# A change to a kernel

A Trainium2 kernel in raw Bass. Each change is traced through the code before it is run; then its result is given, and at the end why.

## The inputs

From the reference program:

~~~python
D_MODEL = 1024
BATCH = 1
SEQ = 512
DEPTH = 1
DEC_BATCH = 8
DEC_SEQ = 8
PAST_LEN = 1024
PAGE_SIZE = 128
SSM_WIDTH = D_MODEL // 2
SSM_GROUP = 16
SSM_GROUPS = SSM_WIDTH // SSM_GROUP
SSM_STATE = 64
N_HEADS = 8
N_KV_HEADS = 2
Q_PER_KV = N_HEADS // N_KV_HEADS
HEAD_DIM = 64
ATTN_WIDTH = N_HEADS * HEAD_DIM
KV_WIDTH = N_KV_HEADS * HEAD_DIM
WINDOW = 128
ROPE_DIM = HEAD_DIM // 4
ROPE_THETA = 500000.0
SPLITS = [SSM_WIDTH, SSM_WIDTH + ATTN_WIDTH, SSM_WIDTH + ATTN_WIDTH + KV_WIDTH,
          SSM_WIDTH + ATTN_WIDTH + 2 * KV_WIDTH, SSM_WIDTH + ATTN_WIDTH + 2 * KV_WIDTH + D_MODEL]
IN_WIDTH = SSM_WIDTH + ATTN_WIDTH + 2 * KV_WIDTH + 2 * D_MODEL
PEER_HEADS = 8
PEER_KEYS = 128
PEER_EXPERTS = PEER_KEYS * PEER_KEYS
PEER_KEY_DIM = 128
PEER_HALF = PEER_KEY_DIM // 2
PEER_TOPK = 16
PEER_BLOCK = 128
ALPHA = (2.0 * DEPTH) ** 0.25
BETA = (8.0 * DEPTH) ** -0.25
LN_EPS = 1e-5
NEG_INF = -1e30
kernel_name = "hybrid_s5_swa_peer_deepnorm_step"
~~~

The reference program's inputs, by name, type and shape:

~~~text
x_prompt: float32 [1, 512, 1024]
x_sample: float32 [8, 8, 1024]
cache_k_win: float32 [1, 8, 128, 2, 64]
cache_v_win: float32 [1, 8, 128, 2, 64]
state_ssm_re: float32 [1, 8, 32, 64]
state_ssm_im: float32 [1, 8, 32, 64]
w_in: float32 [1, 1024, 3328]
b_in: float32 [1, 3328]
ssm_a_re: float32 [1, 32, 64]
ssm_a_im: float32 [1, 32, 64]
ssm_log_dt: float32 [1, 32]
ssm_b_re: float32 [1, 32, 64, 16]
ssm_b_im: float32 [1, 32, 64, 16]
ssm_c_re: float32 [1, 32, 16, 64]
ssm_c_im: float32 [1, 32, 16, 64]
ssm_d: float32 [1, 512]
w_glu: float32 [1, 512, 2048]
b_glu: float32 [1, 2048]
attn_sinks: float32 [1, 8]
w_attn_up: float32 [1, 512, 1024]
w_out: float32 [1, 1024, 1024]
ln1_g: float32 [1, 1024]
ln1_b: float32 [1, 1024]
peer_wq: float32 [1, 1024, 1024]
peer_k1: float32 [1, 8, 128, 64]
peer_k2: float32 [1, 8, 128, 64]
peer_u: float32 [1, 16384, 1024]
peer_v: float32 [1, 16384, 1024]
ln2_g: float32 [1, 1024]
ln2_b: float32 [1, 1024]
~~~

## The kernel

This version passes the check below. Parts that the changes do not touch are left out, as marked.

~~~python
import math
from contextlib import ExitStack
import numpy as np
import concourse.bass as bass
from concourse import mybir
F32, U32 = mybir.dt.float32, mybir.dt.uint32
ALU, ACT = mybir.AluOpType, mybir.ActivationFunctionType
AX = mybir.AxisListType.X
DM, SEQ, NSEQ, STEP, PAST = 1024, 512, 8, 8, 1024
SSM, G, GC, NS = 512, 32, 16, 64
NH, NKV, HD, WIN, ROPE = 8, 2, 64, 128, 16
HP = NH // NKV
NE, KEYS, TOPK, HALF = 16384, 128, 16, 64
TOK = NSEQ * STEP + SEQ
CH = TOK // STEP
GP = G // 2
KT = DM // 128
ALPHA, EPS, NEG = 2.0 ** 0.25, 1e-5, -1e30
TILES = [(0, 64)] + [(64 + 128 * j, 128) for j in range(4)]
GROUPS = [[1, 0], [2, 3, 4]]
COLS = [(0, 192), (192, 384)]
# ... lines 22 to 40 stand in the diff
          ("sinkp", NH), ("sinks", NKV), ("iota", TOPK), ("bqkv", 768)]
SM, _c = {}, 0
for _n, _w in _SMALL:
    SM[_n] = (_c, _c + _w)
    _c += _w
# ... lines 46 to 51 stand in the diff
         ("s", 0, 1), ("gates", 0, 4), ("gates", 0, 5), ("pv", 0, 1), ("gates", 0, 6), ("gates", 0, 7), ("y", 0), ("y", 1), ("ht",)]
    s += [("merge", 0, m) for m in range(8)]
# ... lines 54 to 62 stand in the diff
        mix.append([("pv", j, kv)] + ([("s", *parts[n + 1])] if n + 1 < len(parts) else []))
    for m in range(8):
# ... lines 65 to 103 stand in the diff
        return [(("u", c, m), "A", [("u", m)]) for c in range(2) for m in range(4)]
    if k in ("ut", "uc"):
# ... lines 106 to 132 left out
    if k == "xt":
        return [(("xt", a[0], hf), "A", []) for hf in range(2)]
    if k == "wq":
# ... lines 136 to 142 stand in the diff
    if k == "g":
        return [(("g", *a), "A", [])]
    if k == "tr":
        return [(("tr", *a), "A", [("du", a[0])])]
    if k == "h":
        return [(("h", *a), "A", [])]
    if k == "v":
        sums = [(("va", t, hf), "D", []) for t in DENSE for hf in range(2)] if a[0] == 0 else []
        return sums + [(("v", *a), None, [("dv", a[0])])]
    if k == "fold_sum":
        return [(("po", 0, hf), "D", []) for hf in range(2)]
    return []
class Plan:
    def __init__(self):
        self.items = schedule()
        self.filled, self.drained, self.before, self.bank = {}, {}, {}, {}
        self.passed, self.index, self.pieces, self.stream, self.last_use = {}, {}, [], [], {}
        scores = self.items.index(("sc", ORDER[0], 0))
        scores_read = 0
        last, n, counts, turn, hot_turn, kinds = {}, 0, {"D": 0, "A": 0, "S": 0}, 0, 0, {}
        for at, item in enumerate(self.items):
            kinds[item[0]] = kinds.get(item[0], 0) + 1
            self.index[item] = kinds[item[0]]
            for key, who, pieces in item_jobs(item):
# ... lines 167 to 173 stand in the diff
                    bank = None
# ... lines 175 to 186 stand in the diff
                    self.drained[key] = who, counts[who]
                    self.before[key] = last.get(bank)
                    last[bank] = self.drained[key]
# ... lines 190 to 196 left out
                scores_read += 2
            self.passed[item] = (n, counts["D"], counts["A"], scores_read)
# ... lines 199 to 205 stand in the diff
        def sb(name, shape, dt=F32):
            return ctx.enter_context(nc.sbuf_tensor(name, shape, dt))
        def sem(name):
            return ctx.enter_context(nc.semaphore(name))
        wring = sb("wring", [128, PIECES, 1024])
        small = sb("small", [128, SMC])
        xT = sb("xT", [128, KT, TOK])
        hgT = sb("hgT", [128, 4, TOK])
# ... lines 214 to 229 left out
        def view(at, *dims):
            v = R[:, at:at + math.prod(dims)]
            if len(dims) == 2:
                v = v.rearrange("p (a b) -> p a b", a=dims[0])
            if len(dims) == 3:
                v = v.rearrange("p (a b c) -> p a b c", a=dims[0], b=dims[1])
            if len(dims) == 4:
                v = v.rearrange("p (a b c d) -> p a b c d", a=dims[0], b=dims[1], c=dims[2])
            return v
        ident = s("ident")
# ... lines 240 to 252 left out
        early = hgT[:, :, :].rearrange("p a b -> p (a b)")
# ... lines 254 to 261 left out
        sg = view(11008, 2, 8, 192)
        gateg = [view(2304, 2, 1, 192), view(23936, 2, 3, 384)]
# ... lines 264 to 271 stand in the diff
            return q2P0[:, h, :] if t else hgT[:, h // 2, 64 * (h % 2):64 * (h % 2) + 64]
        ln1, ln2 = view(11008, 2, DM), view(18176, 2, DM)
        x1 = [view(a, DM) for a in (0, 1024, 15104, 16128, 17152)]
        ring_u = [view(5888 + 1024 * i, DM) for i in range(U_RING)]
        ring_v = [view(a, DM) for a in (9984, 20224, 21248, 22272)] + [small[:, SM["h0"][0]:SM["h0"][0] + DM]]
        low_hot = [disc[:, 512 * i:512 * i + 512].rearrange("p (a b) -> p a b", a=HOTS) for i in range(2)]
        high_hot = [view(11776 + 512 * i, HOTS, 128) for i in range(2)]
        turned = [xT[:, 3 * i:3 * i + 3, 0:128] for i in range(2)]
# ... lines 280 to 287 stand in the diff
        eq = view(13056, NH * TOPK // 2, TOPK)
        acc = view(14080, DM)
        scr = view(2048, 256)
        v16, i16f = view(2304, 2, NH, TOPK), view(2560, 2, NH, TOPK)
        top = view(2816, NH, TOPK)
        posf, ef = view(2944, 2, NH * TOPK), view(3200, 2, NH * TOPK)
        gts, gtf = view(3456, 2, 128), view(3712, 64)
        hdot, hact, aact = view(3776, 2, 128), view(4032, 2, 128), view(4288, 2, 128)
        i16 = view(4544, 2, NH, TOPK).bitcast(U32)
        pos = view(4800, NH, TOPK).bitcast(U32)
        pos2 = view(4928, 2, NH * TOPK).bitcast(U32)
        idx, idxf = view(5184, 2, 128).bitcast(U32), view(5440, 64).bitcast(U32)
        bank = [ctx.enter_context(nc.psum_tensor(f"bank{i}", [128, 512], F32)) for i in range(8)]
        filled = sem("bank_filled")
        drained = {"D": sem("bank_drained_by_vector"), "A": sem("bank_drained_by_scalar"), "S": sem("scores_read_by_vector")}
        w_here = [sem(f"weights_in_slot{i}") for i in range(PIECES)]
        small_in, xT_in, caches_in, x_in, ln_in = (sem(n) for n in ("small_in", "xT_in", "caches_in", "x_in", "ln_in"))
        tables_in = sem("ssm_parameters_in")
        xT2_in, x2_in, ln2_in = sem("xT2_in"), sem("x2_in"), sem("ln2_in")
        vstep, astep, pstep = sem("vector_step"), sem("scalar_step"), sem("gpsimd_step")
        tables_ready = sem("ssm_tables_ready")
        toep_zero = sem("toeplitz_zeroed")
        kernel_ready = sem("impulse_response_ready")
        toep_in = sem("toeplitz_placed")
        states_ready, later_states = sem("chunk_states_ready"), sem("later_chunk_states_ready")
        roped = sem("rotary_done")
        scored = sem("scores_masked")
        expd_s = sem("exponentials_ready")
        probs = sem("probabilities_ready")
        sig = sem("gates_ready")
        merged = sem("merged_part_ready")
# ... lines 319 to 321 left out
        idx_s = sem("expert_indices_ready")
# ... lines 323 to 327 left out
        g_u = [sem(f"u_rows_in{i}") for i in range(len(ring_u))]
        g_v = [sem(f"v_rows_in{i}") for i in range(len(ring_v))]
        dots, v_used, v_used_d = sem("u_dot_done"), sem("v_rows_used"), sem("v_rows_used_by_vector")
        act_s, a_s, diag_s = sem("gelu_ready"), sem("activation_ready"), sem("diagonal_ready")
        y_s, y_out = sem("y_tile_ready"), sem("y_stored")
        kv_out, ssm_out, win_out = sem("kv_stored"), sem("ssm_stored"), sem("cached_window_stored")
        block = ctx.enter_context(nc.Block())
        def wait_item(eng, item):
            f, d, a, sc = plan.passed[item]
            eng.wait_ge(filled, f)
            eng.wait_ge(drained["D"], d)
            eng.wait_ge(drained["A"], a)
            if sc:
# ... lines 341 to 356 stand in the diff
            eng.dma_start(gates[g % 2].rearrange("p b c t -> p b (c t)"),
                          gates_out[:, :, GROUP * g:GROUP * g + GROUP, :].rearrange("b p c t -> p b (c t)")).then_inc(g_in[g % 2], 16)
        @block.sync
        def _(sp):
            xv = io["xT"].rearrange("(k p) n -> p k n", p=128)
            sp.dma_start(xT[:, :, 0:192], xv[:, :, 0:192]).then_inc(xT_in, 16)
# ... lines 363 to 370 stand in the diff
                    for t in GROUPS[1]:
                        t0, tn = TILES[t]
# ... lines 373 to 382 stand in the diff
                    load_gates(sp, 1)
                if p[0] == "du" and p[1] >= 2 * GROUP - 3 and (p[1] + 3) % GROUP == 0 and p[1] + 3 < CHUNKS:
                    g = (p[1] + 3) // GROUP
                    sp.wait_ge(dense_s, GROUP * (g - 1))
                    load_gates(sp, g)
        @block.gpsimd
        def _(pool):
            nc.gpsimd.memset(Tm[:, :, :], 0.0).then_inc(toep_zero, 1)
            for c, o in (("ckn", "kws"), ("cvn", "vws")):
                pool.dma_start(io[o][:, 0:WIN - STEP, :], io[c][:, STEP:WIN, :]).then_inc(win_out, 16)
            wait_item(pool, ("ut",))
            pool.dma_start(kc, io["kcT"]).then_inc(caches_in, 16)
# ... lines 395 to 423 left out
            nc.gpsimd.tensor_tensor(st1, st1, st2, ALU.add).then_inc(pstep, 1)
            pool.wait_ge(pstep, steps + 4)
            nc.gpsimd.tensor_tensor(fin[:, :, :, 1:1 + NSEQ], st1, Wst[:, :, :, 0:NSEQ], ALU.add).then_inc(later_states, 1)
            pool.wait_ge(later_states, 2)
            pool.dma_start(io["ssm"], fin[:, :, :, :].rearrange("p a b c -> p (a b c)")).then_inc(ssm_out, 16)
            for t in GROUPS[0]:
                t0, tn = TILES[t]
                pool.dma_start(x1[t][0:tn, :], io["x"][t0:t0 + tn, :]).then_inc(x_in, 16)
            wait_item(pool, ("merge", 0, 7))
# ... lines 433 to 455 stand in the diff
                                        bass.IndirectOffsetOnAxis(ind[:, k:k + 1], 0)).then_inc(g_v[q % V_RING], 16)
            for q in range(U_RING):
# ... lines 458 to 466 left out
        def _(pe):
            def enter(key):
                if plan.before[key]:
                    who, n = plan.before[key]
                    pe.wait_ge(drained[who], n)
                return bank[plan.bank[key]]
            def after(key):
# ... lines 474 to 482 stand in the diff
                    pe.wait_ge(xT2_in if c else xT_in, 16)
                    for m in range(4):
# ... lines 485 to 680 left out
            def do_sc(t, i):
# ... lines 682 to 685 left out
                for side in range(2):
                    rows = slice(64 * side, 64 * side + 64)
                    b = enter(("sc", t, side, i))
                    for h in range(4):
                        last = mm(b[0:tn, 128 * h:128 * h + 128], q2T(t, 4 * i + h)[rows], k12[rows, 4 * i + h, :],
                                  start=True, stop=True)
# ... lines 692 to 709 stand in the diff
                last.then_inc(filled, 1)
            def do_g(t, i):
                n = DENSE.index(t) * (128 // HOTS) + i
                pe.wait_ge(low_s, n + 1)
                pe.wait_ge(high_s, HOTS * (n + 1))
# ... lines 715 to 724 left out
                last.then_inc(filled, 1)
            def do_h(c):
# ... lines 727 to 733 stand in the diff
                pe.wait_ge(dense_s, c + 1)
                for j, t in enumerate(DENSE):
                    for hf in range(2):
                        b = enter(("va", t, hf)) if c == 0 else bank[2 * j + hf]
# ... lines 738 to 751 stand in the diff
        @block.vector
        def _(dve):
            V = nc.vector
            steps = [0]
            def step(ins):
                steps[0] += 1
                ins.then_inc(vstep, 1)
                dve.wait_ge(vstep, steps[0])
            def drain(key, ins):
                who, n = plan.drained[key]
                ins.then_inc(drained[who], 1)
                dve.wait_ge(drained[who], n)
# ... lines 764 to 944 left out
            def do_merge(g, m):
# ... lines 946 to 949 left out
                gt, q = gateg[g][:, m % 2, :, :], partg[g]
# ... lines 951 to 972 left out
            def do_wo(t):
# ... lines 974 to 976 left out
                for hf in range(2):
                    b = full(("wo", t, hf))
                    half = slice(512 * hf, 512 * hf + 512)
                    drain(("wo", t, hf), V.scalar_tensor_tensor(out=x1[t][0:tn, half], in0=x1[t][0:tn, half], scalar=ALPHA,
                                                                in1=b[0:tn, :], op0=ALU.mult, op1=ALU.add))
# ... lines 982 to 986 left out
                    drain(("wq", g, h), V.tensor_copy(q2B[h], b[:, 0:COLS[g][1]]))
            def top_keys(t, h):
                tn = TILES[t][1]
                for side in range(2):
                    b = full(("sc", t, side, h // 4))
                    sc = b[0:tn, 128 * (h % 4):128 * (h % 4) + 128]
                    va, vb = v16[0:tn, side, h, 0:8], v16[0:tn, side, h, 8:16]
# ... lines 994 to 998 left out
                    drain(("sc", t, side, h // 4), ins) if h % 4 == 3 else step(ins)
# ... lines 1000 to 1007 left out
                step(V.match_replace(out=rest, in_to_replace=top[0:tn, h, 0:8], in_values=cd, imm_value=-3.0e38))
# ... lines 1009 to 1022 stand in the diff
                step(V.tensor_scalar(pos2[0:tn, 0, half], p64, 4, None, ALU.logical_shift_right))
# ... lines 1024 to 1026 left out
                for side in range(2):
# ... lines 1028 to 1031 left out
                                         [tn, NH // 2, TOPK, TOPK]), ALU.mult))
                    step(V.tensor_reduce(ef[0:tn, side, half], eq[0:tn], AX, ALU.add))
# ... lines 1034 to 1040 stand in the diff
                step(V.reciprocal(rs, sm))
                V.tensor_tensor(gt, gt, rs.unsqueeze(2).broadcast_to([tn, NH // 2, TOPK]), ALU.mult).then_inc(idx_s, 1)
                dve.wait_ge(idx_s, 2 * n + part + 1)
            def do_top(t, h):
# ... lines 1045 to 1065 stand in the diff
                if q % STEP_SLOTS == GATE_LAG % STEP_SLOTS and 0 <= q - GATE_LAG < NQ:
                    gated((q - GATE_LAG) // STEP_SLOTS)
                if q == 128:
# ... lines 1069 to 1084 stand in the diff
                if n >= 2:
                    dve.wait_ge(filled, plan.filled[("g", DENSE[(n - 2) * HOTS // 128], (n - 2) % (128 // HOTS))])
                high, gate = turned[t % 2][:, 0, :], turned[t % 2][:, 2, :]
                for k in range(HOTS):
                    at = HOTS * i + k
                    V.tensor_scalar(high_hot[n % 2][:, k, :], iota, high[:, at:at + 1], gate[:, at:at + 1], ALU.is_equal, ALU.mult).then_inc(high_s, 1)
            def do_h(c):
# ... lines 1092 to 1095 left out
                dve.wait_ge(drained["A"], plan.drained[("h", c)][1])
                of = lambda x: x.rearrange("p (b t) -> p b t", t=BLOCK)
                V.tensor_tensor(of(A[c % 2]), of(hg[c % 2]), gates[g % 2][:, :, c % GROUP, :], ALU.mult).then_inc(dense_s, 1)
# ... lines 1099 to 1118 stand in the diff
        @block.scalar
        def _(act):
            S = nc.scalar
            steps = [0]
            def step(ins):
                steps[0] += 1
                ins.then_inc(astep, 1)
                act.wait_ge(astep, steps[0])
            def drain(key, ins):
                who, n = plan.drained[key]
                ins.then_inc(drained["A"], 1)
                act.wait_ge(drained["A"], n)
# ... lines 1131 to 1250 left out
            def do_xt(t):
                t0, tn = TILES[t]
                for hf in range(2):
                    b = full(("xt", t, hf))
                    drain(("xt", t, hf), copy(xT[:, 4 * hf:4 * hf + 4, t0:t0 + tn], b[:, :].rearrange("p (k n) -> p k n", k=4)[:, :, 0:tn]))
            def do_wq(g, h):
                if h % 2 == 0 or g == 0:
                    if h == 0:
                        wait_item(act, ("wo", GROUPS[g][-1]))
                    b = full(("wq", g, h))
                    if g == 0:
# ... lines 1262 to 1274 stand in the diff
                act.dma_start(gtf[64:128, :], gts[0:64, n % 2, 64:128]).then_inc(fold_in, 16)
                act.dma_start(x1[0][64:128, :], x1[0][0:64, :]).then_inc(fold_in, 16)
            def do_slot(q):
# ... lines 1278 to 1292 stand in the diff
                    wait_item(act, ("wq", 0, 7))
                if t - 2 in DENSE:
                    act.wait_ge(filled, plan.filled[("g", t - 2, 128 // HOTS - 1)])
                drain(("gt", t), copy(turned[t % 2], b[:, 0:384].rearrange("p (a n) -> p a n", a=3)))
            def low_hots(t, i):
                n = DENSE.index(t) * (128 // HOTS) + i
                if n >= 2:
                    act.wait_ge(filled, plan.filled[("g", DENSE[(n - 2) * HOTS // 128], (n - 2) % (128 // HOTS))])
# ... lines 1301 to 1305 left out
            def do_g(t, i):
# ... lines 1307 to 1311 left out
                blk, part = divmod(HOTS * n, BLOCK)
# ... lines 1313 to 1315 left out
                drain(("g", t, i), copy(stage[blk % 2].rearrange("p c t -> p t c")[:, part:part + HOTS, :], b[:, :].rearrange("p (t c) -> p t c", t=HOTS)))
                if part + HOTS == BLOCK:
                    act.dma_start(gates_out[blk], stage[blk % 2]).then_inc(g_out[blk % 2], 16)
            def do_tr(c, hf):
                b = full(("tr", c, hf))
                drain(("tr", c, hf), copy(UT[c % 2][:, 4 * hf:4 * hf + 4, :], b[:, :].rearrange("p (k n) -> p k n", k=4)))
            def do_h(c):
                if c >= 2:
                    act.wait_ge(dense_s, c - 1)
                b = full(("h", c))
                drain(("h", c), S.activation(hg[c % 2], b[:, 0:DT], ACT.Gelu))
# ... lines 1327 to 1333 stand in the diff
                    "wo": do_wo, "xt": do_xt, "wq": do_wq, "choose": do_choose, "fold": do_fold, "slot": do_slot, "gt": do_gt, "g": do_g,
                    "tr": do_tr, "h": do_h, "final": do_final}
# ... lines 1336 to 1342 left out
def packed_inputs(I):
# ... lines 1344 to 1347 left out
    wu, wq, wkv, wgs, wga = np.split(w_in, [512, 1024, 1280, 2304], axis=1)
    bu, bq, bkv, bgs, bga = np.split(b_in, [512, 1024, 1280, 2304])
    wq = wq.reshape(DM, NH, HD)[:, order].reshape(DM, 512)
    bq = bq.reshape(NH, HD)[order].reshape(512)
    kmaj = lambda w: w.reshape(-1, 128, w.shape[1]).transpose(1, 0, 2)
    wu, wq, wkv, wgs, wga = (kmaj(w) for w in (wu, wq, wkv, wgs, wga))
    glu, up = kmaj(f("w_glu")), kmaj(f("w_attn_up").reshape(NH, HD, DM)[order].reshape(512, DM))
    wo, wpq = kmaj(f("w_out")), kmaj(f("peer_wq"))
# ... lines 1356 to 1370 left out
    for t, (t0, tn) in enumerate(TILES):
# ... lines 1372 to 1376 left out
    for hf in range(2):
# ... lines 1378 to 1387 left out
    parts = {
        "ident": np.eye(128, dtype=np.float32), "fold": np.tile(np.eye(64, dtype=np.float32), (2, 1)),
# ... lines 1390 to 1408 left out
def kernel(**inputs):
# ... lines 1410 to 1412 left out
    arrays, io = {}, {}
    for name, a in packed_inputs(inputs).items():
        arrays["in_" + name] = a
        io[name] = nc.dram_tensor("in_" + name, a.shape, mybir.dt.from_np(a.dtype), kind="ExternalInput").ap()
    for name, shape in OUTS.items():
        io[name] = nc.dram_tensor("out_" + name, shape, F32, kind="ExternalOutput").ap()
# ... lines 1419 to 1425 left out
~~~

## The check

Each version is built for the chip and then run in the instruction-level simulator with its race detector on. The run must end, and the outputs must be finite and agree with the reference within bounds. A version can fail by a data race, a semaphore race, a deadlock, NaN or inf, wrong values, a read of memory that it has not written, or a refusal by the build. The simulator fills memory that was never written with NaN and refuses most reads of bytes that still belong to an earlier tile.

## Change 1, to the kernel above

~~~diff
--- before.py
+++ after.py
@@ -22,19 +22,21 @@
 FIRST = 24
 ORDER = [1, 0, 2, 3, 4]
 PIECES = 8
-DENSE = [2, 3, 4]
-DT = 128 * len(DENSE)
+GATHER, DENSE = [1, 0, 2], [3, 4]
+SELECT = [1, 3, 4, 0, 2]
+DT, D0 = 128 * len(DENSE), 320
 CHUNKS = NE // 128
-NQ = 128 + 64
-N_PE = 88
+SLOT_BASE = {1: 0, 0: 128, 2: 192}
+NQ = 128 + 64 + 128
 STEP_SLOTS = 4
 ACT_LAG, GATE_LAG, DIAG_LAG, ADD_LAG = 5, 6, 7, 8
 V_LAG = 4
-PRE = N_PE + ADD_LAG
-TOPS_AT = (9, 10, 12, 14, 16, 18, 20, 22, 24, 25)
 DIAGS = 8
 HOTS, BLOCK, GROUP = 4, 32, 8
 U_RING, V_RING = 4, 5
+TABLE_SLOTS = [1, 3, 5, 7]
+SPAN = {"qkv": 11, "turn": 2, "s": 8, "pv": 3, "gates": 10, "merge": 8, "wo": 14, "xt": 1, "wq": 5, "sc": 1, "top": 5, "choose": 9,
+        "gt": 1, "g": 2, "fold": 1}
 _SMALL = [("bu", 4), ("ident", 128), ("fold", 64), ("are", GP), ("aim", GP), ("ldt", GP), ("bb", 2 * GP * GC),
           ("cc", 2 * GP * GC), ("k12", NH * KEYS), ("maskp", 2 * WIN),
           ("h0", 2 * GP * NSEQ), ("dskip", G * GC), ("masks", 2 * (WIN + 64)), ("rope", 5 * ROPE), ("bgs", 8), ("bga", 8), ("bglu", 16),
@@ -46,6 +48,10 @@
 SMC = _c
 def n_slots(t):
     return 64 if t == 0 else 128
+def tile_of(q):
+    return 1 if q < 128 else 0 if q < 192 else 2
+def weighed_by_vector(q):
+    return q >= 96 + 32 or (q < 96 and q % 2 == 1)
 def schedule():
     s = [("tables",), ("u",), ("ut",), ("uc",), ("qkv", 0), ("qkv", 1), ("turn", 0), ("turn", 1), ("wt",), ("k",), ("ws",),
          ("rec",), ("ss",), ("gates", 0, 0), ("gates", 0, 1), ("pvs",), ("s", 0, 0), ("gates", 0, 2), ("gates", 0, 3), ("pv", 0, 0),
@@ -54,9 +60,12 @@
     s += [("wo", 1), ("wo", 0), ("xt", 1), ("xt", 0)] + [("wq", 0, h) for h in range(4)] + [("sc", 1, 0)]
     s += [("wq", 0, h) for h in range(4, 8)]
     s += [("top", 1, h) for h in range(4)] + [("sc", 1, 1), ("choose", 1, 0)]
+    def selection(t):
+        return [[("sc", t, 0), ("sc", t, 1), ("top", t, 0)] if t > 2 else [("sc", t, 0), ("top", t, 0)]] + \
+            [[("top", t, h)] for h in (1, 2, 3)] + [[("choose", t, 0)]] + \
+            [([] if t > 2 or h > 4 else [("sc", t, 1)]) + [("top", t, h)] for h in range(4, 8)] + \
+            [[("choose", t, 1)] + ([("gt", t)] if t in DENSE else [("fold",)] if t == 0 else [])]
     first = [[("top", 1, h)] for h in range(4, 8)] + [[("choose", 1, 1)]]
-    tops = [[("sc", 0, 0), ("top", 0, 0)]] + [[("top", 0, h)] for h in (1, 2, 3)] + [[("choose", 0, 0)], [("sc", 0, 1), ("top", 0, 4)]]
-    tops += [[("top", 0, h)] for h in (5, 6, 7)] + [[("choose", 0, 1), ("fold",)]]
     mix = [[("qkv", 2)], [("qkv", 3)], [("qkv", 4)], [("turn", 2), ("turn", 3), ("turn", 4), ("s", 1, 0)]]
     parts = [(j, kv) for j in range(1, 4) for kv in range(2)]
     for n, (j, kv) in enumerate(parts):
@@ -65,39 +74,43 @@
         mix += [[("gates", 1, m)], [("merge", 1, m)]]
     mix += [[("wo", 2)], [("wo", 3), ("xt", 2)], [("wo", 4), ("xt", 3)], [("xt", 4), ("wq", 1, 0)]]
     mix += [[("wq", 1, h)] for h in range(1, 8)]
-    mix = [(first.pop(0) if first else []) + entry + (tops.pop(0) if n in TOPS_AT else []) for n, entry in enumerate(mix)]
-    assert not tops and not first
+    mix = [(first.pop(0) if first else []) + entry for entry in mix]
     hots = []
-    for t in DENSE:
-        some = [[("sc", t, 0), ("sc", t, 1), ("top", t, 0)]] + [[("top", t, h)] for h in (1, 2, 3)] + [[("choose", t, 0)]]
-        some += [[("top", t, h)] for h in range(4, 8)] + [[("choose", t, 1), ("gt", t)]]
+    for t in [*DENSE, 0]:
+        some = selection(t)
         for n, entry in enumerate(some):
-            entry += hots[:len(hots) // (len(some) - n)]
-            hots = hots[len(hots) // (len(some) - n):]
+            take = -(-len(hots) // (len(some) - n))
+            entry += hots[:take]
+            hots = hots[take:]
         mix += some
-        hots = [("g", t, i) for i in range(128 // HOTS)]
-    mix += [hots[i:i + 4] for i in range(0, len(hots), 4)]
-    q = 0
-    for n, entry in enumerate(mix):
-        while q < PRE and q * len(mix) <= n * PRE:
+        hots = [("g", t, i) for i in range(128 // HOTS)] if t in DENSE else []
+    pre, q, at = 128 + ADD_LAG, 0, 0
+    total = sum(SPAN[item[0]] for entry in mix for item in entry)
+    for entry in mix:
+        while q < pre and q * total <= at * pre:
             s.append(("slot", q))
             q += 1
         s += entry
-    s += [("slot", q) for q in range(q, PRE)] + [("evac",)]
+        at += sum(SPAN[item[0]] for item in entry)
+    s += [("slot", n) for n in range(q, pre)] + [("close",), ("final", 1)]
     s += [("tr", 0, 0), ("tr", 0, 1), ("tr", 1, 0), ("h", 0), ("tr", 1, 1)]
-    q, end = PRE, NQ + ADD_LAG
+    q, end, late = pre, NQ + ADD_LAG, selection(2)
     for c in range(CHUNKS):
         s += [("tr", c + 2, 0)] if c + 2 < CHUNKS else []
         s += [("h", c + 1)] if c + 1 < CHUNKS else []
-        while q < end and (q - PRE) * (CHUNKS - 4) <= c * (end - PRE):
+        if c % 2 == 0 and late:
+            s += late.pop(0)
+        while q < end and (q - pre) * (CHUNKS - 6) <= c * (end - pre):
             s.append(("slot", q))
             q += 1
-            if q == 128 + ADD_LAG:
-                s.append(("final", 1))
+            if q == 192 + ADD_LAG:
+                s += [("fold_sum",), ("final", 0)]
         s += [("tr", c + 2, 1)] if c + 2 < CHUNKS else []
         s.append(("v", c))
-    assert q == end
-    return s + [("fold_sum",)] + [("final", t) for t in DENSE] + [("final", 0)]
+        if q == end and ("final", 2) not in s:
+            s.append(("final", 2))
+    assert q == end and not late
+    return s + [("final", t) for t in DENSE]
 def item_jobs(item):
     k, a, ad = item[0], item[1:], "AD"
     if k == "u":
@@ -136,7 +149,7 @@
         return [(("wq", *a), ad[a[1] % 2] if a[0] else "A", [(a[0], "wq", a[1])])]
     if k == "sc":
         return [(("sc", a[0], side, a[1]), "S", []) for side in range(2)]
-    if k == "evac":
+    if k == "close":
         return [(("po", 1, hf), "D", []) for hf in range(2)]
     if k == "gt":
         return [(("gt", *a), "A", [])]
@@ -167,7 +180,7 @@
                 if key[0] == "po":
                     bank = 6 + key[2]
                 elif key[0] in ("tr", "h"):
-                    bank = 7 if key[0] == "tr" else 6
+                    bank = 5 if key[0] == "tr" else 4
                 elif key[0] == "va":
                     bank = 2 * DENSE.index(key[1]) + key[2]
                 elif key[0] == "v":
@@ -175,12 +188,12 @@
                 elif key[0] in ("gt", "g"):
                     bank, hot_turn = hot_turn % 2, hot_turn + 1
                 elif key[0] == "sc":
-                    bank = key[2] + (4 if key[3] == 0 or key[1] < 2 else 2)
+                    bank = key[2] + {1: 4, 0: 2, 2: 6}.get(key[1], 4 - 2 * key[3])
                 elif at < scores:
                     bank, turn = turn % 8, turn + 1
                 else:
                     bank, turn = turn % 4, turn + 1
-                n += key[0] != "va" and key[:2] != ("po", 1)
+                n += key[0] != "va"
                 self.filled[key], self.bank[key] = n, bank
                 if who:
                     counts[who] += 1
@@ -199,7 +212,12 @@
 def hybrid_step(nc, io):
     plan = Plan()
     pieces = plan.pieces + plan.stream
-    piece_no = {p: i for i, p in enumerate(pieces)}
+    slot_of, nth_of, before_in_slot, holds = {}, {}, {}, {}
+    for i, p in enumerate(pieces):
+        slot = i % PIECES if i < len(plan.pieces) else TABLE_SLOTS[(i - len(plan.pieces)) % len(TABLE_SLOTS)]
+        slot_of[p], before_in_slot[p] = slot, holds.get(slot)
+        nth_of[p] = nth_of[holds[slot]] + 1 if slot in holds else 1
+        holds[slot] = p
     gates_out = nc.dram_tensor("gates_by_chunk", (DT // BLOCK, 128, CHUNKS, BLOCK), F32, kind="Internal").ap()
     ctx = ExitStack()
     with ctx:
@@ -264,8 +282,7 @@
         partg = [view(2688, 2, 192), view(30848, 2, 384)]
         mTg = [view(23296, KT, 192), view(27776, KT, 384)]
         q2P0 = view(23296, NH, WIN)
-        q2B = [hgT[:, :, :].rearrange("p a b -> p (a b)")[:, DT * h:DT * h + DT] for h in range(6)] + \
-              [view(11008 + DT * h, DT) for h in range(2)]
+        q2B = [view(31488, 384)] + [wring[:, 2 * ((h - 1) // 2), 384 * ((h - 1) % 2):384 * ((h - 1) % 2) + 384] for h in range(1, NH)]
         def q2T(t, h):
             if t > 1:
                 return q2B[h][:, rel(t):rel(t) + TILES[t][1]]
@@ -280,8 +297,8 @@
         stage = [view(23296 + 4096 * i, CHUNKS, BLOCK) for i in range(2)]
         iota, gd = view(5632, 128), view(5504, 128)
         UT = [view(11008 + 1024 * i, KT, 128) for i in range(2)]
-        hg = [early[:, DT * i:DT * i + DT] for i in range(2)]
-        A = [early[:, 2 * DT + DT * i:2 * DT + DT * i + DT] for i in range(2)]
+        hg = [hgT[:, i, 192:192 + DT] for i in range(2)]
+        A = [hgT[:, 2 + i, 192:192 + DT] for i in range(2)]
         gates = [view(23296 + GROUP * DT * i, DT // BLOCK, GROUP, BLOCK) for i in range(2)]
         diag = small[:, SM["bb"][0]:SM["cc"][1]].rearrange("p (a b) -> p a b", a=DIAGS)
         cand = view(13056, TOPK, TOPK)
@@ -341,16 +358,15 @@
                 eng.wait_ge(drained["S"], sc)
         def group(t):
             return int(t > 1)
+        def set_of(t):
+            return GATHER.index(t) % 2
         def gates_of(t):
-            return gd if t in DENSE else gts[:, ORDER.index(t), :]
+            return gd if t in DENSE else gts[:, set_of(t), :]
         def rel(t):
             return TILES[t][0] - COLS[group(t)][0]
-        slot_base = {1: 0, 0: 128}
-        on_dve = [q >= N_PE for q in range(NQ)]
-        by_pe = [min(q + 1, N_PE) for q in range(NQ)]
-        by_dve = [max(q + 1 - N_PE, 0) for q in range(NQ)]
-        def tile_of(q):
-            return 1 if q < 128 else 0
+        on_dve = [weighed_by_vector(q) for q in range(NQ)]
+        by_dve = [sum(on_dve[:q + 1]) for q in range(NQ)]
+        by_pe = [q + 1 - by_dve[q] for q in range(NQ)]
         def wait_v_used(eng, q):
             eng.wait_ge(v_used_d if on_dve[q] else v_used, by_dve[q] if on_dve[q] else by_pe[q])
         def load_gates(eng, g):
@@ -363,8 +379,8 @@
             for i, p in enumerate(pieces):
                 if i == 1:
                     sp.dma_start(xT[:, :, 192:TOK], xv[:, :, 192:TOK]).then_inc(xT2_in, 16)
-                if i >= PIECES:
-                    sp.wait_ge(filled, plan.filled[plan.last_use[pieces[i - PIECES]]])
+                if before_in_slot[p]:
+                    sp.wait_ge(filled, plan.filled[plan.last_use[before_in_slot[p]]])
                 if p == (1, "wo", 0):
                     wait_item(sp, ("ht",))
                     sp.dma_start(ln2, io["lnp"].rearrange("p (a b) -> p a b", a=4)[:, 2:4, :]).then_inc(ln2_in, 16)
@@ -373,10 +389,10 @@
                         sp.dma_start(x1[t][0:tn, :], io["x"][t0:t0 + tn, :]).then_inc(x2_in, 16)
                 if p[0] in ("du", "dv"):
                     c = p[1]
-                    sp.dma_start(wring[:, i % PIECES, :], io["pu" if p[0] == "du" else "pv"][128 * c:128 * c + 128, :]).then_inc(w_here[i % PIECES], 16)
+                    sp.dma_start(wring[:, slot_of[p], :], io["pu" if p[0] == "du" else "pv"][128 * c:128 * c + 128, :]).then_inc(w_here[slot_of[p]], 16)
                 else:
-                    sp.dma_start(wring[:, i % PIECES, :], io["w"][i]).then_inc(w_here[i % PIECES], 16)
-                if i == len(plan.pieces) + PIECES - 1:
+                    sp.dma_start(wring[:, slot_of[p], :], io["w"][i]).then_inc(w_here[slot_of[p]], 16)
+                if i == len(plan.pieces) + len(TABLE_SLOTS) - 1:
                     for k in range(2):
                         sp.wait_ge(g_out[k], 16 * (DT // BLOCK // 2))
                     load_gates(sp, 0)
@@ -433,23 +449,20 @@
             pool.dma_start(ln1, io["lnp"].rearrange("p (a b) -> p a b", a=4)[:, 0:2, :]).then_inc(ln_in, 16)
             wait_item(pool, ("ht",))
             def place(q):
-                n, t = ORDER.index(tile_of(q)), tile_of(q)
-                k = q - slot_base[t]
-                return k, idxf if t == 0 else idx[:, n, :], n
+                t = tile_of(q)
+                return q - SLOT_BASE[t], idxf if t == 0 else idx[:, set_of(t), :]
             def u_row(q):
-                k, ind, n = place(q)
+                k, ind = place(q)
                 if q == 128:
                     pool.wait_ge(fold_in, 16 * 5)
-                if k == 0:
-                    pool.wait_ge(idx_s, 2 * n + 1 + n)
-                if q == 64:
-                    pool.wait_ge(idx_s, 2)
+                elif k == 0 or k == 64:
+                    pool.wait_ge(idx_s, 2 * SELECT.index(tile_of(q)) + (2 if k else 1))
                 if q >= U_RING:
                     pool.wait_ge(dots, q - U_RING + 1)
                 pool.indirect_dma_start(ring_u[q % U_RING], None, io["pu"],
                                         bass.IndirectOffsetOnAxis(ind[:, k:k + 1], 0)).then_inc(g_u[q % U_RING], 16)
             def v_row(q):
-                k, ind, n = place(q)
+                k, ind = place(q)
                 if q >= V_RING:
                     wait_v_used(pool, q - V_RING)
                 pool.indirect_dma_start(ring_v[q % V_RING], None, io["pv"],
@@ -474,9 +487,8 @@
                 who, n = plan.drained[key]
                 pe.wait_ge(drained[who], n)
             def arrived(*p):
-                i = piece_no[p]
-                pe.wait_ge(w_here[i % PIECES], 16 * (i // PIECES + 1))
-                return wring[:, i % PIECES, :]
+                pe.wait_ge(w_here[slot_of[p]], 16 * nth_of[p])
+                return wring[:, slot_of[p], :]
             mm, tr = nc.tensor.matmul, nc.tensor.transpose
             def do_u():
                 for c, (c0, cn) in enumerate(COLS):
@@ -692,18 +704,23 @@
                     last.then_inc(filled, 1)
             def do_slot(q):
                 j = q - ADD_LAG
-                if not 0 <= j < N_PE:
+                if not 0 <= j < NQ or on_dve[j]:
                     return
                 if j == 0:
                     enter(("po", 1, 0)), enter(("po", 1, 1))
-                pe.wait_ge(diag_s, j + 1)
+                d = by_pe[j] - 1
+                pe.wait_ge(diag_s, d + 1)
                 pe.wait_ge(g_v[j % V_RING], 16 * (j // V_RING + 1))
                 for hf in range(2):
-                    last = mm(bank[6 + hf][:, :], diag[:, j % DIAGS, :], ring_v[j % V_RING][:, 512 * hf:512 * hf + 512],
-                              start=j == 0, stop=j == N_PE - 1)
+                    last = mm(bank[6 + hf][:, :], diag[:, d % DIAGS, :], ring_v[j % V_RING][:, 512 * hf:512 * hf + 512],
+                              start=d == 0, stop=False)
                 last.then_inc(v_used, 1)
+            def do_close():
+                pe.wait_ge(v_used_d, by_dve[127])
+                for hf in range(2):
+                    mm(bank[6 + hf][:, :], ident, acc[:, 512 * hf:512 * hf + 512], start=False, stop=True).then_inc(filled, 1)
             def do_gt(t):
-                pe.wait_ge(idx_s, 2 * ORDER.index(t) + 2)
+                pe.wait_ge(idx_s, 2 * SELECT.index(t) + 2)
                 b = enter(("gt", t))
                 for i, of in enumerate((ef[:, 0, :], ef[:, 1, :], gd)):
                     last = tr(b[:, 128 * i:128 * i + 128], of, ident)
@@ -727,7 +744,7 @@
                 b = enter(("h", c))
                 after(("tr", c, 1))
                 for k in range(KT):
-                    last = mm(b[:, 0:DT], UT[c % 2][:, k, :], xT[:, k, COLS[1][0]:TOK], start=k == 0, stop=k == KT - 1)
+                    last = mm(b[:, 0:DT], UT[c % 2][:, k, :], xT[:, k, D0:TOK], start=k == 0, stop=k == KT - 1)
                 last.then_inc(filled, 1)
             def do_v(c):
                 w = arrived("dv", c)
@@ -738,14 +755,14 @@
                         last = mm(b[:, :], A[c % 2][:, 128 * j:128 * j + 128], w[:, 512 * hf:512 * hf + 512], start=c == 0, stop=c == CHUNKS - 1)
                 last.then_inc(filled, 1)
             def do_fold_sum():
-                pe.wait_ge(v_used_d, by_dve[NQ - 1])
+                pe.wait_ge(v_used_d, by_dve[191])
                 for hf in range(2):
                     b = enter(("po", 0, hf))
                     mm(b[0:64, :], s("fold"), acc[:, 512 * hf:512 * hf + 512], start=True, stop=True).then_inc(filled, 1)
             here = {"u": do_u, "ut": do_ut, "uc": do_uc, "wt": do_wt, "k": do_k, "ws": do_ws, "y": do_y, "ht": do_ht, "qkv": do_qkv,
                     "turn": do_turn, "ss": do_ss, "pvs": do_pvs, "s": do_s, "pv": do_pv, "gates": do_gates, "merge": do_merge,
                     "wo": do_wo, "xt": do_xt, "wq": do_wq, "sc": do_sc, "slot": do_slot, "gt": do_gt, "g": do_g, "tr": do_tr, "h": do_h,
-                    "v": do_v, "fold_sum": do_fold_sum}
+                    "v": do_v, "close": do_close, "fold_sum": do_fold_sum}
             for item in plan.items:
                 if item[0] in here:
                     here[item[0]](*item[1:])
@@ -1009,14 +1026,14 @@
                 step(V.max(out=top[0:tn, h, 8:16], in_=rest))
                 step(V.max_index(out=pos[0:tn, h, 8:16], in_max=top[0:tn, h, 8:16], in_values=rest))
             def do_choose(t, part):
-                n, tn = ORDER.index(t), TILES[t][1]
+                n, tn = SELECT.index(t), TILES[t][1]
                 heads, half = slice(4 * part, 4 * part + 4), slice(64 * part, 64 * part + 64)
                 if t == DENSE[0] and part == 0:
                     step(V.scalar_tensor_tensor(out=iota.rearrange("p (a b) -> p a b", a=8),
                                                 in0=s("iota")[:, 0:8].unsqueeze(2).broadcast_to([128, 8, TOPK]), scalar=float(TOPK),
                                                 in1=s("iota").unsqueeze(1).broadcast_to([128, 8, TOPK]), op0=ALU.mult, op1=ALU.add))
-                if t > DENSE[0] and part == 0:
-                    dve.wait_ge(filled, plan.filled[("gt", t - 1)])
+                if n and SELECT[n - 1] in DENSE and part == 0:
+                    dve.wait_ge(filled, plan.filled[("gt", SELECT[n - 1])])
                 gt = gates_of(t)[0:tn, half].rearrange("p (h k) -> p h k", h=NH // 2)
                 p64 = pos[0:tn, heads].rearrange("p h k -> p (h k)")
                 V.tensor_tensor(gt, top[0:tn, heads], top[0:tn, heads, 0:1].broadcast_to([tn, NH // 2, TOPK]), ALU.subtract).then_inc(sc_s, 1)
@@ -1034,7 +1051,7 @@
                 if t not in DENSE:
                     step(V.scalar_tensor_tensor(out=ef[0:tn, 0, half], in0=ef[0:tn, 0, half], scalar=float(KEYS), in1=ef[0:tn, 1, half],
                                                 op0=ALU.mult, op1=ALU.add))
-                    step(V.tensor_copy(idx[0:tn, n, half], ef[0:tn, 0, half]))
+                    step(V.tensor_copy(idx[0:tn, set_of(t), half], ef[0:tn, 0, half]))
                 dve.wait_ge(sce_s, 2 * n + part + 1)
                 sm, rs = stat[0:tn, 20:24], stat[0:tn, 28:32]
                 step(V.tensor_reduce(sm, gt, AX, ALU.add))
@@ -1045,21 +1062,25 @@
                 top_keys(t, h)
             def gated(c):
                 t = tile_of(STEP_SLOTS * c)
-                n, k = ORDER.index(t), STEP_SLOTS * c - slot_base[t]
-                gt = gtf if t == 0 else gts[:, 0, :]
+                n, k = set_of(t), STEP_SLOTS * c - SLOT_BASE[t]
+                gt = gtf if t == 0 else gts[:, n, :]
                 dve.wait_ge(act_s, c + 1)
                 k = slice(k, k + STEP_SLOTS)
                 V.tensor_tensor(aact[:, n, k], hact[:, n, k], gt[:, k], ALU.mult).then_inc(a_s, 1)
             def add_row(q):
                 t = tile_of(q)
-                n, k = ORDER.index(t), q - slot_base[t]
+                n, k = set_of(t), q - SLOT_BASE[t]
                 dve.wait_ge(a_s, q // STEP_SLOTS + 1)
                 dve.wait_ge(g_v[q % V_RING], 16 * (q // V_RING + 1))
-                if k == 0:
+                if by_dve[q] > 1:
+                    dve.wait_ge(v_used_d, by_dve[q] - 1)
+                if q == SLOT_BASE[t] or by_dve[q] == 1:
+                    if t == 0:
+                        dve.wait_ge(filled, plan.filled[("po", 1, 1)])
+                    if t == 2:
+                        dve.wait_ge(filled, plan.filled[("po", 0, 1)])
                     V.tensor_scalar(acc, ring_v[q % V_RING], aact[:, n, k:k + 1], None, ALU.mult).then_inc(v_used_d, 1)
                 else:
-                    if by_dve[q] > 1:
-                        dve.wait_ge(v_used_d, by_dve[q] - 1)
                     V.scalar_tensor_tensor(out=acc, in0=ring_v[q % V_RING], scalar=aact[:, n, k:k + 1], in1=acc,
                                            op0=ALU.mult, op1=ALU.add).then_inc(v_used_d, 1)
             def do_slot(q):
@@ -1069,16 +1090,12 @@
                     dve.wait_ge(fold_in, 16 * 5)
                 if q < NQ:
                     t = tile_of(q)
-                    n, k = ORDER.index(t), q - slot_base[t]
+                    n, k = set_of(t), q - SLOT_BASE[t]
                     dve.wait_ge(g_u[q % U_RING], 16 * (q // U_RING + 1))
                     V.tensor_tensor_reduce(out=ring_u[q % U_RING], in0=ring_u[q % U_RING], in1=x1[t], scale=1.0, scalar=0.0,
                                            op0=ALU.mult, op1=ALU.add, accum_out=hdot[:, n, k:k + 1]).then_inc(dots, 1)
-                if N_PE <= q - ADD_LAG < NQ:
+                if 0 <= q - ADD_LAG < NQ and on_dve[q - ADD_LAG]:
                     add_row(q - ADD_LAG)
-            def do_evac():
-                dve.wait_ge(v_used, N_PE)
-                for hf in range(2):
-                    drain(("po", 1, hf), V.tensor_copy(acc[:, 512 * hf:512 * hf + 512], bank[6 + hf][:, :]))
             def do_g(t, i):
                 n = DENSE.index(t) * (128 // HOTS) + i
                 dve.wait_ge(drained["A"], plan.drained[("gt", t)][1])
@@ -1099,20 +1116,20 @@
             def do_final(t):
                 tn = TILES[t][1]
                 dve.wait_ge(ln2_in, 16)
-                if t == 1:
-                    dve.wait_ge(v_used_d, by_dve[127])
-                    step(V.scalar_tensor_tensor(out=x1[1], in0=x1[1], scalar=ALPHA, in1=acc, op0=ALU.mult, op1=ALU.add))
+                if t == 2:
+                    dve.wait_ge(v_used_d, by_dve[NQ - 1])
+                    step(V.scalar_tensor_tensor(out=x1[t], in0=x1[t], scalar=ALPHA, in1=acc, op0=ALU.mult, op1=ALU.add))
                 else:
                     for hf in range(2):
                         half = slice(512 * hf, 512 * hf + 512)
-                        key = ("va", t, hf) if t else ("po", 0, hf)
-                        dve.wait_ge(filled, plan.filled[key if t == 0 else ("v", CHUNKS - 1)])
+                        key = ("va", t, hf) if t in DENSE else ("po", t, hf)
+                        dve.wait_ge(filled, plan.filled[("v", CHUNKS - 1) if t in DENSE else key])
                         drain(key, V.scalar_tensor_tensor(out=x1[t][0:tn, half], in0=x1[t][0:tn, half], scalar=ALPHA,
                                                           in1=bank[plan.bank[key]][0:tn, :], op0=ALU.mult, op1=ALU.add))
                 layer_norm(x1[t][0:tn, :], x1[t][0:tn, :], tn, ln2).then_inc(y_s, 1)
             here = {"tables": do_tables, "wt": do_wt, "k": do_k, "ws": do_ws, "rec": do_rec, "qkv": do_qkv, "ss": do_ss, "pvs": do_pvs,
                     "s": do_s, "pv": do_pv, "merge": do_merge, "wo": do_wo, "wq": do_wq, "top": do_top, "choose": do_choose,
-                    "slot": do_slot, "evac": do_evac, "g": do_g, "h": do_h, "final": do_final}
+                    "slot": do_slot, "g": do_g, "h": do_h, "final": do_final}
             for item in plan.items:
                 if item[0] in here:
                     here[item[0]](*item[1:])
@@ -1262,13 +1279,13 @@
                         step(copy(q2T(0, h), b[:, 0:64]))
                     drain(("wq", g, h), copy(q2B[h] if g else q2T(1, h), b[:, 0:COLS[g][1]] if g else b[:, 64:192]))
             def do_choose(t, part):
-                n, tn = ORDER.index(t), TILES[t][1]
+                n, tn = SELECT.index(t), TILES[t][1]
                 half = slice(64 * part, 64 * part + 64)
                 act.wait_ge(sc_s, 2 * n + part + 1)
                 S.activation(gates_of(t)[0:tn, half], gates_of(t)[0:tn, half], ACT.Exp).then_inc(sce_s, 1)
             def do_fold():
-                n = ORDER.index(0)
-                act.wait_ge(idx_s, 2 * n + 2)
+                n = set_of(0)
+                act.wait_ge(idx_s, 2 * SELECT.index(0) + 2)
                 act.dma_start(idxf[0:64, :], idx[0:64, n % 2, 0:64]).then_inc(fold_in, 16)
                 act.dma_start(idxf[64:128, :], idx[0:64, n % 2, 64:128]).then_inc(fold_in, 16)
                 act.dma_start(gtf[0:64, :], gts[0:64, n % 2, 0:64]).then_inc(fold_in, 16)
@@ -1278,15 +1295,16 @@
                 j = q - ACT_LAG
                 if j % STEP_SLOTS == 0 and 0 <= j < NQ:
                     t = tile_of(j)
-                    n, k = ORDER.index(t), slice(j - slot_base[t], j - slot_base[t] + STEP_SLOTS)
+                    n, k = set_of(t), slice(j - SLOT_BASE[t], j - SLOT_BASE[t] + STEP_SLOTS)
                     act.wait_ge(dots, j + STEP_SLOTS)
                     S.activation(hact[:, n, k], hdot[:, n, k], ACT.Gelu).then_inc(act_s, 1)
                 j = q - DIAG_LAG
-                if 0 <= j < N_PE:
+                if 0 <= j < NQ and not on_dve[j]:
+                    d = by_pe[j] - 1
                     act.wait_ge(a_s, j // STEP_SLOTS + 1)
-                    if j >= DIAGS:
-                        act.wait_ge(v_used, j - DIAGS + 1)
-                    S.activation(diag[:, j % DIAGS, :], ident, ACT.Copy, scale=aact[:, 0, j:j + 1]).then_inc(diag_s, 1)
+                    if d >= DIAGS:
+                        act.wait_ge(v_used, d - DIAGS + 1)
+                    S.activation(diag[:, d % DIAGS, :], ident, ACT.Copy, scale=aact[:, set_of(tile_of(j)), j:j + 1]).then_inc(diag_s, 1)
             def do_gt(t):
                 b = full(("gt", t))
                 if t == DENSE[0]:
@@ -1327,7 +1345,7 @@
             def do_final(t):
                 t0, tn = TILES[t]
                 deviation(tn)
-                act.wait_ge(y_s, [1, *DENSE, 0].index(t) + 1)
+                act.wait_ge(y_s, [1, 0, 2, *DENSE].index(t) + 1)
                 act.dma_start(io["y"][t0:t0 + tn, :], x1[t][0:tn, :]).then_inc(y_out, 16)
             here = {"tables": do_tables, "u": do_u, "ut": do_ut, "uc": do_uc, "wt": do_wt, "k": do_k, "ws": do_ws, "y": do_y, "ht": do_ht,
                     "turn": do_turn, "ss": do_ss, "pvs": do_pvs, "s": do_s, "pv": do_pv, "gates": do_gates, "merge": do_merge,
~~~

### Trace

1. The diff, hunk by hunk.
- Constants: DENSE becomes [3, 4] (DT 256), GATHER [1, 0, 2], SELECT [1, 3, 4, 0, 2]; NQ 192 → 320; TABLE_SLOTS [1, 3, 5, 7]; SPAN paces the slots.
- `tile_of`, `weighed_by_vector`: odd q below 96 and all q ≥ 128 go to VectorE.
- `schedule`: selection of 3, 4, 0 in the mix; `("close",)`, `("final", 1)` after the slots; selection of tile 2, `("fold_sum",)`, `("final", 0)`, `("final", 2)` inside the chunk loop.
- `item_jobs`, `Plan`: "evac" becomes "close"; tr/h move to banks 5/4; sc of tile 2 to 6/7; ("po", 1) now counts in `filled`.
- Piece slots: `slot_of`, `nth_of`, `before_in_slot`, used by SP and PE.
- q2B moves to R at 31488 and the even wring slots; hg and A move to hgT columns 192:448.
- Gate, index and gelu buffers use `set_of`; GpSimd waits use SELECT.
- PE: slot matmuls for 80 rows, `do_close`, fold_sum waits `by_dve[191]`.
- VectorE: `add_row`, `do_final`; ScalarE: diagonals and y order.

2. Row split. Odd q < 96 gives 48 VectorE rows of tile 1; the 48 even rows and q = 96..127 give 80 PE rows. q=0: `by_pe[0]` is 1, d=0, `start=d == 0`. q=127: `by_dve[127]` = 48, `by_pe[127]` = 80, d=79, `stop=False`. `do_close` waits `pe.wait_ge(v_used_d, by_dve[127])` and adds acc through ident with `stop=True`. The Trainium skill's PSUM page lets later matmuls without first_mm add where the bit is set, so the group is right if no other matmul enters banks 6 and 7. After `scores`, the rotation is `turn % 4`, tile 1 scores use 4/5, tiles 3/4 use 4/5 and 2/3, tile 0 uses 2/3. Banks 6/7 stay alone until close.

3. Is acc overwritten while close reads it? q=1 has `by_dve[q] == 1`, so `tensor_scalar` starts acc. At q=128 the line `dve.wait_ge(filled, plan.filled[("po", 1, 1)])` waits for the second close matmul, the last increment. At q=192 the wait on ("po", 0, 1) does the same for fold_sum. Closed by those two waits.

4. `filled` counting: `n += key[0] != "va"` counts two for close, and `do_close` attaches an increment to each of its two matmuls; fold_sum likewise two. PE walks `plan.items`, so the counts agree.

5. Diagonals: `d % DIAGS` on ScalarE and PE, with `act.wait_ge(v_used, d - DIAGS + 1)`. At d=8 the wait is 1, the release of diag 0. At d=79 it is 72. `diag_s` reaches d+1. `scale=aact[:, set_of(tile_of(j)), j:j + 1]` has j < 128 and set 0. Sound.

6. Index waits: tile 1 k=0 waits 1, k=64 waits 2. Tile 2: k=0 waits 2*4+1 = 9, k=64 waits 10. `do_choose` increments idx_s to 2n+part+1 with n from SELECT, and the schedule order is 1, 3, 4, 0, 2. Tile 0 waits on fold_in 80, from five DMAs. Tile 2's selection is popped at c = 0, 2, …, 18. Slots advance by 192/122 per chunk, so slot 192 falls near c=36, after idx_s has reached 10.

7. Scores of tile 2 in banks 6/7: `before` of ("sc", 2, 0, 0) is the po 1 drain, done in ("final", 1), which stands before the chunk loop. Later users of 6/7 follow scores by `drained["S"]`. Closed.

8. Piece slots: `plan.pieces` stay at i % 8, the tables cycle through 1, 3, 5, 7. `nth_of` counts per slot and PE waits `16 * nth_of[p]`, while SP waits the last use of `before_in_slot[p]`; one load per slot is in flight. The even slots then hold q2B. Whether wq(1, h) pieces fall so that slot 2*((h-1)//2) is already read when q2B[h] is written depends on the number of pieces, which stands in left-out lines. R's size is also left out, so the end of `view(31488, 384)` cannot be checked.

9. hg and A: columns 192:448 of rows 0..3 of hgT. Tile 0's q2T uses columns 0:128 there, so scores of tile 0 do not meet them. The h matmul reads `xT[:, k, D0:TOK]`, 576−320 = 256 columns = DT. Shapes agree.

10. Drain counts, as for `filled`. Do the VectorE drains happen in the order in which Plan numbers them? Plan gives `self.drained[key] = who, counts[who]`, where counts rises per item in schedule order. The unchanged "v" case returns `sums = [(("va", t, hf), "D", []) ...] if a[0] == 0`, so the four va keys are numbered at ("v", 0), the end of chunk c=0. fold_sum gives ("po", 0, hf) "D" at its own item.
Let K be the D count after ("final", 1)'s two drains, which the plan numbered at close.
- ("v", 0): va keys get K+1, K+2, K+3, K+4. Nothing in the chunk loop adds another D: tr and h are "A", sc is "S", gt and g are "A".
- ("fold_sum",): appended once q is 200, that is after slot 199. (199−136)·122 = 7686 ≤ 192c gives c=41 (192·40 = 7680 falls short). It is well after ("v", 0), so po 0 gets K+5 and K+6.

11. What VectorE does: it walks `plan.items`. ("final", 0) follows fold_sum at c=41, while ("final", 3) and ("final", 4), the only places that drain va, are the last items. In `do_final(0)`, key = ("po", 0, 0), and
`drain(key, V.scalar_tensor_tensor(...))` runs
`who, n = plan.drained[key]`, `ins.then_inc(drained[who], 1)`, `dve.wait_ge(drained[who], n)`.
The semaphore holds K before, K+1 after the instruction. The wait asks for K+5. The missing four increments belong to va drains later on VectorE's own in-order stream, behind this wait.

12. Could anyone else raise that semaphore? drained["D"] is "bank_drained_by_vector"; the printed ScalarE `drain` increments only `drained["A"]`, and scores use "S". Could an earlier wait or an excess count help? Every earlier D drain also waits for its exact number. The old schedule closed this: fold_sum stood after every chunk and `final` ran DENSE first, then 0, so the va drains preceded po 0 in both orders. The new schedule moves fold_sum and final 0 forward but leaves va numbered at ("v", 0). ("final", 1) is unaffected: close and final 1 are adjacent, before ("v", 0).

13. Consequences: VectorE stops in final 0 of tile 0, `dense_s` stops, PE waits in `do_v`, GpSimd waits for `dots`, SP waits for `filled`. Nothing times out of it.

14. Weighing. Step 11 is certain on every schedule, since VectorE waits for its own later instructions. The unseen items of step 8 (piece alignment under q2B, the size of R) could only add an earlier refusal or race, and nothing printed shows one. The forecast is a hang, with VectorE stuck after the first half of tile 0's final sum.

Verdict before the run: it deadlocks (chance of passing: 4 in 100).

### Result

The version deadlocked.

~~~text
DeadlockException: Deadlock detected!
simulate(): machine quiescent with 14 timeline(s) still parked — deadlock:
  Core 0: ACT waits for PE, PE waits for PL, PL waits for ACT.
  Core 0: ACT is stuck at I-17311 (Activation, kernel.py:1152): bank_filled (Sem100) is 320 and must be >= 321. PE I-6555 (Matmult, kernel.py:734) would add 1, but comes 6 instructions after I-6547, where PE is stuck; 528 more instructions would add to it.
  Core 0: PE is stuck at I-6547 (Matmult, kernel.py:715): v_rows_in0 (Sem154) is 384 and must be >= 400. PL I-2176 (DMACopy, kernel.py:468) would add 16, but comes 4 instructions after I-2169, where PL is stuck; 39 more instructions would add to it.
  Core 0: PL is stuck at I-2169 (EventSemaphore, just before kernel.py:462): folded_sample_in (Sem142) is 0 and must be >= 80. ACT I-17382 (DMACopy, kernel.py:1289) would add 16, but comes 48 instructions after I-17311, where ACT is stuck; 4 more instructions would add to it.
  Core 0: DVE is stuck at I-13509 (EventSemaphore, just before kernel.py:1095): folded_sample_in (Sem142) is 0 and must be >= 80. ACT I-17382 (DMACopy, kernel.py:1289) would add 16, but comes 48 instructions after I-17311, where ACT is stuck; 4 more instructions would add to it.
  Core 0: SP is stuck at I-270 (EventSemaphore, just before kernel.py:373): gates_stored0 (
~~~

## Trying a fix

PE waits for `v_rows_in0` 400: row 120, in slot 128. Pool and VectorE both wait for `folded_sample_in` 80, at `q == 128`. Of the five fold DMAs, the first comes 48 instructions after ScalarE's stop. The new pacing emits slot q once `q * total <= at * pre`, so slot 128 of 136 precedes `("fold",)` in the last selection entry. VectorE's `("choose", 0, 1)`, which fold needs, lies behind it as well. Rows from 128 need fold first; holding slots 128 to 135 until the mix ends supplies it and keeps the pacing. SP's line is cut. Step 11's fault remains behind this one: the `va` drains are numbered before `("po", 0, hf)` but executed after. Numbering them at the last `v` restores the order; banks 0 to 3 have no other user between.

~~~diff
--- before.py
+++ after.py
@@ -88,5 +88,5 @@
     total = sum(SPAN[item[0]] for entry in mix for item in entry)
     for entry in mix:
-        while q < pre and q * total <= at * pre:
+        while q < 128 and q * total <= at * pre:
             s.append(("slot", q))
             q += 1
@@ -161,5 +161,5 @@
         return [(("h", *a), "A", [])]
     if k == "v":
-        sums = [(("va", t, hf), "D", []) for t in DENSE for hf in range(2)] if a[0] == 0 else []
+        sums = [(("va", t, hf), "D", []) for t in DENSE for hf in range(2)] if a[0] == CHUNKS - 1 else []
         return sums + [(("v", *a), None, [("dv", a[0])])]
     if k == "fold_sum":
~~~

Slots 128 to 135 now follow fold on every engine, so Pool can fetch row 128 and then row 120. In final 0 the two drains ask for K+1 and K+2, and the dense tiles take the next four numbers; `enter` at chunk 0 still finds the same previous drain of banks 0 to 3. The risk lies in left-out lines: scratch shared by the earlier finals, piece alignment under q2B, or a race never reached before. Passing is more likely than not. Chance of passing: 77 in 100.

The patched version passed the check.

The pass confirms that both hunks together suffice in the simulator; neither was run alone, so the need for the `va` hunk rests on the code, and the patched version was not run on a chip. It cures both faults. It gives up the overlap of slots 128 to 132 with the last three selection entries, bunching them after the mix. Counting the `va` drains on a semaphore of their own would mend the second as well.

## Why change 1 failed

By the code, an in-order engine must not wait for its own later instruction, whether through the fold or through a drain number. The Trainium skill's page on debugging hangs lists unsatisfiable semaphore waits as a cause of hangs, so a chip would hang too (not run). Before the change PRE was 88 + 8 = 96, so slot 128 came after the mix, and the dense finals preceded final 0.

The trace in hindsight. The outcome was foreseen through a later fault. Steps 10 to 12 hold by the code, but the run stopped before that point. Step 6 counted "fold_in 80, from five DMAs" but did not place slot 128 against the fold, which decides the case.

Step 13 is false: "VectorE stops in final 0 of tile 0"; it stopped at slot 128's `fold_in` wait. "GpSimd waits for `dots`" is false: it waited for `fold_in`. "PE waits in `do_v`" is false: it stopped in `do_slot` on `v_rows_in0`. "SP waits for `filled`" is false: it was parked on `gates_stored0`. Step 14 is false: "VectorE stuck after the first half of tile 0's final sum". Step 8 rested on left-out lines; the patched version passed with R's size and the q2B placement unchanged, so the check finds no fault in either.

To carry over. When a change in pacing moves slots into an earlier part of a shared schedule, place each slot that carries a one-time wait (here slot 128 on `fold_in`) against the item that raises it, on every in-order engine. A first fault found does not end the search: an earlier one may stop the run before it.
